# A change to a kernel

A Trainium2 kernel in Tile. Each change is traced through the code before it is run; then its result is given, and at the end why.

## The inputs

From the reference program:

~~~python
D_MODEL = 1024
BATCH = 1
SEQ = 2048
DEPTH = 1
GRID_W = 64
CTX_LEN = 256
HG_DIM = 128
HG_WIDTH = D_MODEL // 2
HG_HEADS = HG_WIDTH // HG_DIM
MLP_WIDTH = D_MODEL - HG_WIDTH
MLP_HEADS = 4
MLP_DIM = MLP_WIDTH // MLP_HEADS
MLP_CHUNK = 128
SCAN_CHUNK = 32
MIX_WIDTH = HG_WIDTH + MLP_WIDTH
PROJ_WIDTH = 5 * HG_WIDTH + 2 * MLP_WIDTH
D_FF = 2816
CONV_W = 3
EPS = 1e-6
kernel_name = "hybrid_hgrn2_gmlp_dit_prefix"
_drawn_inputs = setup_inputs
def setup_inputs(seed: int = 0) -> dict:
    key = jax.random.key(seed)
    ks = jax.random.split(key, 22)
    nrm = jax.random.normal
    L, D, F = DEPTH, D_MODEL, D_FF
    return {
        "x": nrm(ks[0], (BATCH, SEQ, D), jnp.float32),
        "c": nrm(ks[1], (BATCH, D), jnp.float32),
        "ctx": nrm(ks[2], (BATCH, CTX_LEN, D), jnp.float32),
        "c_ctx": nrm(ks[3], (D,), jnp.float32),
        "w_ada": nrm(ks[4], (L, D, 6 * D), jnp.float32) * (0.5 * D ** -0.5),
        "b_ada": nrm(ks[5], (L, 6 * D), jnp.float32) * 0.02,
        "norm_mix": 1.0 + 0.1 * nrm(ks[6], (L, D), jnp.float32),
        "norm_ffn": 1.0 + 0.1 * nrm(ks[7], (L, D), jnp.float32),
        "w_in": nrm(ks[8], (L, D, PROJ_WIDTH), jnp.float32) * D ** -0.5,
        "lb_logits_fwd": nrm(ks[9], (L, HG_WIDTH), jnp.float32),
        "lb_logits_bwd": nrm(ks[10], (L, HG_WIDTH), jnp.float32),
        "hg_norm": 1.0 + 0.1 * nrm(ks[11], (L, HG_WIDTH), jnp.float32),
        "sgu_norm_g": 1.0 + 0.1 * nrm(ks[12], (L, MLP_WIDTH), jnp.float32),
        "sgu_norm_b": 0.02 * nrm(ks[13], (L, MLP_WIDTH), jnp.float32),
        "w_spatial": nrm(ks[14], (L, MLP_HEADS, MLP_CHUNK, MLP_CHUNK), jnp.float32) * MLP_CHUNK ** -0.5,
        "b_spatial": 1.0 + 0.1 * nrm(ks[15], (L, MLP_HEADS, MLP_CHUNK), jnp.float32),
        "w_out": nrm(ks[16], (L, MIX_WIDTH, D), jnp.float32) * MIX_WIDTH ** -0.5,
        "w_up": nrm(ks[17], (L, D, 2 * F), jnp.float32) * D ** -0.5,
        "conv_w": nrm(ks[18], (L, CONV_W, CONV_W, F), jnp.float32) / CONV_W,
        "conv_b": 0.02 * nrm(ks[19], (L, F), jnp.float32),
        "w_down": nrm(ks[20], (L, F, D), jnp.float32) * F ** -0.5,
        "norm_final": 1.0 + 0.1 * nrm(ks[21], (D,), jnp.float32),
    }
def setup_inputs(seed=0):
    import zlib
    import numpy as np
    out = dict(_drawn_inputs(seed))
    spreads = {}
    factors = {'ctx': 200.0,
     'c_ctx': 123.725,
     'hg_norm': 3.737,
     'sgu_norm_g': 3.804,
     'sgu_norm_b': 25.181,
     'b_spatial': 3.641,
     'conv_b': 8.0}
    for name, (base, spread) in spreads.items():
        noise = np.random.default_rng([zlib.crc32(name.encode()), seed]).standard_normal(out[name].shape)
        drawn = base * np.exp(spread * noise) if base else spread * noise
        out[name] = __import__('jax').numpy.asarray(drawn.astype(out[name].dtype))
    for name, factor in factors.items():
        out[name] = (out[name] * factor).astype(out[name].dtype)
    return out
~~~

## The kernel

This version passes the check below. Parts that the changes do not touch are left out, as marked.

~~~python
from contextlib import ExitStack
import numpy as np
import concourse.bass as bass
from concourse import mybir
from concourse.masks import make_identity
from concourse._compat import with_exitstack
F32 = mybir.dt.float32
F32R = mybir.dt.float32r
BF16 = mybir.dt.bfloat16
U8 = mybir.dt.uint8
AF = mybir.ActivationFunctionType
ALU = mybir.AluOpType
PSUM = bass.MemoryType.PSUM
DRAM = bass.MemoryType.DRAM
P = 128
D = 1024
NK = D // P
SEQ = 2048
TH = SEQ // 2
NCH = TH // P
CTX = 256
HW = 512
NH = 4
# ... lines 24 to 29 left out
SB = 32
NB_ = LV.index(SB)
AL = 512
# ... lines 33 to 36 left out
        same = (i[:, None] // (2 * b)) == (i[None, :] // (2 * b))
        opp = (i[:, None] // b) != (i[None, :] // b)
        m.append(same & opp)
    m.append(np.eye(P, dtype=bool))
    return np.ascontiguousarray(np.stack(m, 1).reshape(P, 8 * P).astype(np.float32))
def view(t, off, dims):
    return bass.AP(t.tensor, t.offset + off, [list(t.ap[0])] + [list(d) for d in dims])
# ... lines 44 to 59 left out
def tile_trunk(ctx, tc, x, c, cx, c_ctx, w_ada, b_ada, norm_mix, norm_ffn, w_in, hg_norm, sgu_g, sgu_b,
               w_sp, b_sp, w_out, w_up, conv_w, conv_b, w_down, norm_final, masks, out):
    nc = tc.nc
    V, S, G, T = nc.vector, nc.scalar, nc.gpsimd, Tensor(nc.tensor)
    ld = nc.sync.dma_start
    st = nc.sync.dma_start
    pin = tc.keep_in_program_order
# ... lines 67 to 91 left out
    def rstd(pool, ss, n, scale, bias=EPS, keep=lambda i: i):
        r = pool.tile([P, 8], F32, tag="rs", name="rs", bufs=2)
        keep(G.tensor_scalar(out=r[:, :n], in0=ss, scalar1=scale, scalar2=bias, op0=ALU.mult, op1=ALU.add))
# ... lines 95 to 97 left out
    def split(hi, lo, raw, eng=None, keep=lambda i: i):
        keep(S.copy(hi, raw))
        (eng or G).tensor_sub(lo, raw, hi.bitcast(F32))
    def mm3(ps, lhi, llo, rhi, rlo, first, last):
        T.matmul(ps, lhi, rhi, start=first, stop=False)
        T.matmul(ps, lhi, rlo, start=False, stop=False)
        T.matmul(ps, llo, rhi, start=False, stop=last)
    class Pump:
        def __init__(self):
            self.tasks, self.soon, self.at = [], [], 0.0
        def add(self, g):
            self.tasks.append(g)
        def later(self, fn, wait):
            self.soon.append((T.t + wait, fn))
        def step(self):
            while self.tasks:
# ... lines 114 to 118 left out
                self.at = T.t + wait
# ... lines 120 to 135 left out
    hg_q, df_q, bg_q = Pump(), Pump(), Pump()
# ... lines 137 to 141 left out
    with es1:
        ps = es1.enter_context(tc.tile_pool(name="ps1", bufs=1, space=PSUM, reuse_waits="tile"))
        p1 = es1.enter_context(tc.tile_pool(name="p1", bufs=1, reuse_waits="tile"))
        pm = es1.enter_context(tc.tile_pool(name="pm", bufs=1, reuse_waits="tile"))
        pk = esk.enter_context(tc.tile_pool(name="pk", bufs=1, side="right", reuse_waits="tile"))
        ph = esh.enter_context(tc.tile_pool(name="ph", bufs=1, side="right", reuse_waits="tile"))
# ... lines 148 to 156 left out
        raws, turn = {"w": [0, 1, 2], "b": [1, 2]}, {"w": 0, "b": 0}
# ... lines 158 to 166 left out
        def split_w(key, late=False):
            if key not in w_raw:
                load_raw(key)
            raw, at = w_raw[key], w_free.pop(0)
            hi = p1.tile([P, NK, P], F32R, tag=f"whi{at}", name="whi", align_bytes=AL)
            lo = p1.tile([P, NK, P], F32R, tag=f"wlo{at}", name="wlo", align_bytes=AL)
            S.copy(hi, raw)
            def low():
                i = V.tensor_sub(lo, raw, hi.bitcast(F32))
                if late:
                    pin(i)
                del w_raw[key]
            w_late.append(low)
            if not late:
                split_low()
            return hi, lo, at
# ... lines 183 to 185 left out
        def put(dst, src, wait=2.5):
            hg_q.later(lambda: pin(st(dst, src)), wait)
        def x_sums():
            return pm.tile([P, 8], F32, tag="xss", name="xss", bufs=2)
        def x_square(xs, ss, i0=0, keep=pin):
            for i, xt in enumerate(xs):
                jk = pm.tile([P, D], BF16, tag="acc", name="xjk")
                keep(S.activation(jk, xt, AF.Square, accum_out=ss[:, i0 + i:i0 + i + 1]))
        def x_scale(xs, ss, keep=pin):
            r = rstd(pm, ss[:, :len(xs)], len(xs), 1.0 / D, keep=keep)
            for i, xt in enumerate(xs):
                keep(V.tensor_scalar(out=xt, in0=xt, scalar1=r[:, i:i + 1], scalar2=None, op0=ALU.mult))
# ... lines 198 to 203 left out
        def x_mod(pt, k, hi, lo, n, eng):
            fl = pm.tile([P, 512], F32, tag="sig", name="xfl", bufs=2)
            modulate(fl[:, :n], pt, 0, k, eng)
            split(hi, lo, fl[:, :n], V)
# ... lines 208 to 210 left out
        ld(cc[:, 0, :], c[0].rearrange("(p k) -> p k", k=8))
        ld(cc[:, 1, :], c_ctx.rearrange("(p k) -> p k", k=8))
        sg = pm.tile([P, 2, 8], F32, name="sg")
        wv = w_ada.rearrange("(p k) e -> p k e", k=8)
        wts, pa, nxt = {}, {}, {}
        pct = [bank("mi"), bank("mi"), bank("mi"), bank("sc")]
        xc = [raw_tile() for i in range(2)]
        acc = ph.tile([P, 2, 512], F32, tag="S", name="acc")
        cw = ph.tile([P, 8 * SB + 34], F32, tag="qs", name="cw")
# ... lines 220 to 222 left out
        def load_ada(g, qs=(0, 1)):
            for q in (qs,) if isinstance(qs, int) else qs:
                t = wa[g // 2][:, 4 * (g % 2) + 2 * q:4 * (g % 2) + 2 * q + 2, :]
                wts[g, q] = t.rearrange("p a (b e) -> p (a b) e", e=512)
                ld(wts[g, q], wv[:, 4 * q:4 * q + 4, g * 512:(g + 1) * 512])
        def ada_products(g, q):
            if q == 0:
                pa[g] = bank("pj")
            for k in range(4 * q, 4 * q + 4):
                i = k % 4 * SB
                T.matmul(pa[g][i:i + SB, :], c32[:, k, :], wts[g, q][:, k % 4, :], start=(q == 0), stop=(q == 1),
# ... lines 234 to 236 left out
        def ada_columns(g):
            pv = bank("pj")
            for j in range(4):
                T.matmul(pv[:, 2 * j:2 * j + 2], acc[:, g % 2, j * P:(j + 1) * P], sel, start=True, stop=True)
            sl = slice(4 * (g % 2), 4 * (g % 2) + 4)
            cols = view(pv, 0, [[1, 2], [2, 4]])
            if g < 2:
                V.tensor_add(s1[:, :, sl], cols, view(bcol, 4 * g, [[0, 2], [1, 4]]))
            else:
                V.tensor_mul(a1[:, :, sl], cols, view(nmix, 4 * (g % 2), [[0, 2], [1, 4]]))
                V.tensor_add(a1[:, :, sl], a1[:, :, sl], view(nb, 4 * (g % 2), [[0, 2], [1, 4]]))
# ... lines 248 to 251 left out
        chl = pk.tile([P, NK, CTX], F32R, tag="F", name="ch", align_bytes=AL)
        cll = ph.tile([P, NK, CTX], F32R, tag="Q", name="cl", align_bytes=AL)
        def ctx_mods(k0):
            fls = [pm.tile([P, 512], F32, tag="sig", name="xfl", bufs=2) for i in range(2)]
            def part(i, n, eng):
                modulate(fls[i][:, n * CTX:(n + 1) * CTX], pct[k0 // 2 + i][:, n * CTX:(n + 1) * CTX], 1, k0 + 2 * i + n, eng)
            def hi(i):
                S.copy(chl[:, k0 + 2 * i:k0 + 2 * i + 2, :], fls[i].rearrange("p (k c) -> p k c", c=CTX))
            def lo(i):
                k = slice(k0 + 2 * i, k0 + 2 * i + 2)
                V.tensor_sub(cll[:, k, :], fls[i].rearrange("p (k c) -> p k c", c=CTX), chl[:, k, :].bitcast(F32))
# ... lines 263 to 270 left out
        def key_tile(tag, shape=(P, TH), dtype=F32, name="K"):
            return pk.tile(list(shape), dtype, tag=tag, name=name, bufs=3 if tag == "M" else 2, align_bytes=AL)
        xg = [ph.tile([P, D], F32, tag="vt", name="xg", bufs=2) for i in range(2)]
        xg += [ph.tile([P, D], F32, tag="sgt", name="xg"), key_tile("R", name="xg")]
        x_rows = [x[i * P:(i + 1) * P, :] for i in range(2 * NCH)]
        with tc.manual_schedule():
            load_ada(2)
            for i in range(2):
                ld(xc[i], cx[0][i * P:(i + 1) * P, :])
# ... lines 280 to 285 left out
            load_raw((0, CTX))
            load_ada(1)
            load_raw((HW, CTX))
# ... lines 289 to 295 left out
            T.transpose(pv[:, :66], vr, ident[:66, :66])
# ... lines 297 to 302 left out
            ss = x_sums()
            x_square(xc, ss, keep=lambda i: i)
            x_scale(xc, ss, keep=lambda i: i)
            ada_products(0, 0)
            for k in range(NK):
                for i in range(2):
                    o = (k % 2) * 256 + i * P
                    T.transpose(pct[k // 2][:, o:o + P], xc[i][:, k * P:(k + 1) * P], ident)
# ... lines 311 to 314 left out
            load_raw((2 * HW, CTX))
            for i in range(4):
                ld(xg[i], x_rows[i])
# ... lines 318 to 320 left out
            nxt[0, CTX] = split_w((0, CTX))
            ada_products(1, 0)
            ada_columns(3)
            opened[0, 0] = bank("pj")
            w_products(opened[0, 0][:, :CTX], nxt[0, CTX], chl, cll, slice(0, CTX), 0, 4)
            nxt[HW, CTX] = split_w((HW, CTX))
            ada_products(1, 1)
# ... lines 328 to 333 stand in the diff
            for k in range(NK):
                pt = bank("mi")
                for i in range(4):
                    pin(T.transpose(pt[:, i * P:(i + 1) * P], xs[i][:, k * P:(k + 1) * P], ident))
                sl = slice(g0 * P, g0 * P + 512)
                x_mod(pt, k, xh[:, k, sl], xl[:, k, sl], 512, S if k % 2 else V)
                if k % 2:
                    yield 1.6
# ... lines 342 to 355 stand in the diff
                if i == 3:
                    x_scale(xs, ss2)
                yield w
# ... lines 359 to 364 stand in the diff
            n = 0
            for g in range(0, NCH, 2):
                for i in range(2):
                    ld(xs[i], x_rows[NCH + g + i])
                yield 6.0
                ss = x_sums()
                x_square(xs, ss)
                x_scale(xs, ss)
                yield 6.0
                for k in range(0, NK, 2):
                    pt = bank("mi")
                    for kk in range(2):
                        for i in range(2):
                            o = kk * 256 + i * P
                            pin(T.transpose(pt[:, o:o + P], xs[i][:, (k + kk) * P:(k + kk + 1) * P], ident))
# ... lines 380 to 387 left out
        def misc():
            mf = pm.tile([P, NB_, SB], F32, tag="gu", name="mf", bufs=2)
            for i in range(0, P, SB):
                ld(mf[i:i + SB], masks.rearrange("p (l j) -> p l j", j=P)[i:i + SB, :NB_, i:i + SB])
            V.tensor_copy(msk, mf)
            yield 1.0
            wsr = pm.tile([P, NH, P], F32, tag="nt", name="wsr", bufs=2)
            ld(wsr, w_sp[0].rearrange("h p q -> p h q"))
            bsb = pm.tile([P, NH, P], F32, tag="nt", name="bsb", bufs=2)
            ld(bsb, b_sp[0:1].broadcast_to([P, NH, P]))
            yield 5.0
            pv = bank("mi")
            for h in range(NH):
                T.transpose(pv[:, h * P:(h + 1) * P], wsr[:, h, :], ident)
            V.tensor_copy(wsT, pv.rearrange("p (h q) -> p h q", q=P))
            yield 2.5
            pv = bank("mi")
            for h in range(NH):
                T.matmul(pv[:, h * P:(h + 1) * P], ones, wsT[:, h, :], start=True, stop=True)
            for h in range(NH):
                V.scalar_tensor_tensor(out=rh[:, h, :], in0=pv[:, h * P:(h + 1) * P], scalar=sgb[:, h:h + 1],
                                       in1=bsb[:, h, :], op0=ALU.mult, op1=ALU.add)
            yield 0.0
        def conv_taps():
            cw = conv_w[0].rearrange("a b (f p) -> (a b f) p", p=P)
            for i in range(2):
                tr = raw_tile()[:99, :P]
                ld(tr, cw[i * 99:(i + 1) * 99, :])
                yield 5.0
                pv = bank("mi")
                T.transpose(pv[:, :99], tr, ident[:99, :99])
                V.tensor_copy(taps[:, i * 99:(i + 1) * 99], pv[:, :99])
        def level_update(arr, W, B, tot, kk):
            n = W // (2 * B)
            nb = W // B
            o = view(arr, 0, [[2 * B, n], [W + B, 2], [1, B]])
            if kk:
                t = view(tot, nb + 1, [[2, n], [-(nb + 1), 2], [0, B]])
            else:
                t = view(tot, 1, [[2, n], [nb - 1, 2], [0, B]])
            V.tensor_mul(o, o, t)
        def next_tot(tot, W, B):
            nb = W // B
            od = B in (1, 4, 16, 64)
            t2 = ph.tile([P, 2 * (W // (2 if od else 4))], F32, tag=f"T{int(od)}", name="tot")
# ... lines 433 to 435 left out
        def run_banks(banks, peek=None):
            keys = [(b[0], b[2]) for b in banks]
            tail = [(peek, 512)] if peek is not None else []
            for i, (col, n0, n, sink, pre) in enumerate(banks):
                if pre is not None:
                    pre()
                up = list(dict.fromkeys(keys[i:] + tail))
# ... lines 443 to 449 stand in the diff
                hiT, loT = (chl, cll) if n == CTX else (xh, xl)
                sl = slice(n0, n0 + n)
                k0 = 4 if (i, n0) in opened else 0
                pj = opened.pop((i, n0)) if k0 else bank("pj")
                for k in range(k0, NK):
                    if k and n == 512:
                        slot()
                        if k == 3:
                            split_low()
                        if k == 6 and len(up) > 2 and up[2] not in nxt and not w_raw:
                            load_raw(up[2])
# ... lines 461 to 463 left out
                if keys[i] not in keys[i + 1:]:
                    w_free.append(nxt.pop(keys[i])[2])
        def tile_banks(col, sink, W=TH, pre=None):
            return [(col, n0, min(512, W), sink, pre if n0 == 0 else None) for n0 in range(0, W, 512)]
        def sink_gate(F, K, d_t, d_k):
            def f(n0, n, pj):
                S.activation(F[:, d_t, n0:n0 + n], pj, AF.Sigmoid)
                S.activation(K[:, d_k, n0:n0 + n], pj, AF.Sigmoid, scale=-1.0)
            return f
        def sink_gate_x(F, KS, d):
            def f(n0, n, pj):
                S.activation(F[:, 1 - d, n0:n0 + n], pj, AF.Sigmoid)
                for h in range(2):
                    S.activation(view(KS[(d + h) % 2], n0 + h, [[2, n // 2]]), view(pj, h, [[2, n // 2]]), AF.Sigmoid,
                                 scale=-1.0)
            return f
        def level_keys(M, R, B, tot):
            nb = TH // B
            M2 = key_tile("M")
            if B == P // 2:
                n = TH // (2 * B)
                keep_, over = (0, [[2 * B, n], [1, B]]), (B, [[2 * B, n], [1, B]])
                S.copy(view(M2, *over), view(R, *over))
                for dst, at, o in ((M2, keep_, nb + 1), (R, over, 0)):
                    V.tensor_mul(view(dst, *at), view(M, *at), view(tot, o, [[2, n], [0, B]]))
                return M2
            n = TH // (4 * B)
            pin(S.copy(view(M2, B, [[4 * B, n], [1, 2 * B]]), view(R, B, [[4 * B, n], [1, 2 * B]])))
            for dst, off, step, o, o2 in ((M2, 0, 3 * B, nb + 1, 1 - nb), (R, B, B, 0, nb + 3)):
                at = (off, [[4 * B, n], [step, 2], [1, B]])
                V.tensor_mul(view(dst, *at), view(M, *at), view(tot, o, [[4, n], [o2, 2], [0, B]]))
            return M2
        def sink_v(vt):
            def f(n0, n, pj):
                vc = pm.tile([P, 512], F32, tag="vv", name="vv", bufs=2)
                S.copy(vc[:, :n], pj)
                def g():
                    pt = bank("mi")
                    for i in range(n // P):
                        T.transpose(pt[:, i * P:(i + 1) * P], vc[:, i * P:(i + 1) * P], ident)
                    S.copy(vt[:, n0:n0 + n], pt[:, :n])
                hg_q.later(g, 2.2)
            return f
        def ctx_state(h, F, K, vt):
            tot = F
# ... lines 509 to 515 stand in the diff
                    o = (2 * d + i) * P
                    T.transpose(pt[:, o:o + P], K[:, d, i * P:(i + 1) * P], ident)
            kt = ph.tile([P, 512], F32, tag="on", name="ckt", bufs=2)
            S.copy(kt, pt)
            yield 2.0
            pd = bank("mi")
            for d in range(2):
                for i in range(2):
                    o = (2 * d + i) * P
                    T.matmul(pd[:, o:o + P], kt[:, o:o + P], vt[:, i * P:(i + 1) * P], start=True, stop=True)
            for d, dst in ((0, hf[h]), (1, hb[h])):
                a, b = (0, 1) if d == 0 else (1, 0)
                t = ph.tile([P, P], F32, tag="cdh", name="cdh", bufs=2)
                S.copy(t, pd[:, (2 * d + a) * P:(2 * d + a + 1) * P])
                V.scalar_tensor_tensor(out=dst, in0=t, scalar=tot[:, 1 - d, b:b + 1],
                                       in1=pd[:, (2 * d + b) * P:(2 * d + b + 1) * P], op0=ALU.mult, op1=ALU.add)
            yield 0.0
        def need(q, what):
            while what not in done:
                if hg_q.soon:
# ... lines 536 to 568 stand in the diff
        sg_d = [dr.tile([P, TH], F32, name=f"sg{h}") for h in range(NH)]
        def sgu(hh, h):
            z, u = {}, {}
            def both(n0):
                if n0 in z and n0 in u:
                    zt = z.pop(n0)
                    G.tensor_mul(zt, zt, u.pop(n0))
# ... lines 576 to 580 left out
            def sv(n0, n, pj):
                gv = pm.tile([P, 512], F32, tag="vv", name="gv", bufs=2)
                S.activation(gv, pj, AF.Gelu)
                def ln():
                    pt = bank("mi")
                    for i in range(4):
                        T.transpose(pt[:, i * P:(i + 1) * P], gv[:, i * P:(i + 1) * P], ident)
# ... lines 588 to 600 left out
                    def mix():
                        pz = bank("mi")
                        for i in range(4):
                            T.matmul(pz[:, i * P:(i + 1) * P], nt[:, i * P:(i + 1) * P], wsT[:, h, :],
                                     start=True, stop=True)
                        V.scalar_tensor_tensor(out=nt.rearrange("p (c q) -> p c q", q=P),
                                               in0=pz.rearrange("p (c q) -> p c q", q=P), scalar=sgg[:, h:h + 1],
                                               in1=view(rh, h * P, [[0, 4], [1, P]]), op0=ALU.mult, op1=ALU.add)
                        z[n0] = nt
                        both(n0)
                    hg_q.later(rows, 3.4)
                    hg_q.later(mix, 7.0)
                hg_q.later(ln, 4.6)
            return su, sv
        def o_out(hh, h, g0, o, sg, what):
            ss = ph.tile([P, 4], F32, tag="oss", name="oss", bufs=4)
            for i in range(4):
                jk = ph.tile([P, P], BF16, tag="ojk", name="ojk", bufs=2)
                S.activation(jk, o[:, i * P:(i + 1) * P], AF.Square, accum_out=ss[:, i:i + 1])
            r = rstd(ph, ss, 4, 1.0 / P)
            def scaled():
                on = ph.tile([P, 512], F32, tag="on", name="on", bufs=2)
                V.tensor_mul(on.rearrange("p (c q) -> p c q", q=P), o.rearrange("p (c q) -> p c q", q=P),
                             view(r, 0, [[1, 4], [0, P]]))
                def gated():
                    pt = bank("mi")
                    for i in range(4):
                        T.transpose(pt[:, i * P:(i + 1) * P], on[:, i * P:(i + 1) * P], ident)
# ... lines 629 to 632 left out
                    if g0:
                        done.add(what)
                hg_q.later(gated, 2.6)
            hg_q.later(scaled, 3.2)
# ... lines 637 to 649 left out
        def hg(hh, h, its):
            F, (M, R), qs = its["F"], its["K"], its["qs"]
            kd = ph.tile([P, TH], F32, tag="T1", name="kd")
            V.tensor_add(kd, M, R)
            Q = ph.tile([P, 2, TH], F32, tag="Q", name="Q", align_bytes=AL)
            for d in range(2):
                V.tensor_mul(Q[:, d, :], qs, F[:, d, :])
            yield 6.5
            near = ph.tile([P, NCH, SB], F32, tag="near", name="near")
            def scores(key, query, w, across, dims):
                pb = bank("sc")[:, :NCH * w].rearrange("p (c t) -> p c t", t=w)
                for c in range(NCH):
                    for i in range(0, P, SB):
# ... lines 663 to 666 left out
                        T.matmul(pb[i:i + SB, c, :], key[:, c * P + i:c * P + i + SB], view(query, off, dims),
                                 start=True, stop=True, tile_position=(0, i))
                return pb
            S.copy(near, scores(kd, qs, SB, False, [[1, SB]]))
            done.add((hh, h, "diag"))
            yield 3.6
            tot = F
            sc = None
            for l, B in enumerate(LV):
                if B == SB:
                    if hh and h:
                        need(df_q, (0, h - 1, "gated"))
                    sc = ph.tile([P, NCH, P], F32, tag="S", name="sc")
                if B < SB:
# ... lines 681 to 683 left out
                    V.copy_predicated(near, view(msk, l * SB, [[0, NCH], [1, SB]]), pb)
                else:
                    pb = scores(M, Q, B, True, [[1, B]])
                    for i in range(0, P, B):
                        t = i + B - 2 * (i % (2 * B))
                        S.copy(sc[i:i + B, :, t:t + B], pb[i:i + B])
                        if B == SB:
                            S.copy(sc[i:i + B, :, i:i + B], near[i:i + B])
# ... lines 692 to 697 left out
            if (hh, h) == (1, NH - 1):
                wo_early("F")
            kt = []
            for K in (M, R):
                kt.append(key_tile("M", name="kt"))
                for g in range(0, TH, 512):
                    pt = bank("mi")
                    for i in range(4):
                        o = g + i * P
                        T.transpose(pt[:, i * P:(i + 1) * P], K[:, o:o + P], ident)
                    S.copy(kt[-1][:, g:g + 512], pt)
            if (hh, h) == (1, NH - 1):
# ... lines 710 to 712 left out
            vt = its["vt"]
            fs = ph.tile([P, NCH + 1, P], F32, tag="fs", name="fs")
            bs_ = ph.tile([P, NCH + 1, P], F32, tag="bst", name="bs_")
            for d, dst, o in ((0, fs, 1), (1, bs_, 0)):
                for g in range(0, NCH, 4):
                    pd = bank("mi")
                    for i in range(4):
                        sl = slice((g + i) * P, (g + i + 1) * P)
                        T.matmul(pd[:, i * P:(i + 1) * P], kt[d][:, sl], vt[:, sl], start=True, stop=True)
# ... lines 722 to 751 left out
            Qb = key_tile("M", name="Qb")
# ... lines 753 to 780 left out
                t = pk.tile([P, 2, D], F32R, tag="F", name="wo", align_bytes=AL)
# ... lines 782 to 784 left out
        def ada_blocks():
            todo = [(e, k) for e in range(8) for k in range(0, 8, 2)]
            wts, accs = [], []
            def load(i):
                if i < len(todo):
# ... lines 790 to 792 left out
                    pin(ld(wt, w_ada[:, col:col + 512].rearrange("(p k) e -> p k e", k=8)[:, k:k + 2, :]))
                    wts.append(wt)
            def open_sum(e):
                if e < 8:
                    accs.append(pm.tile([P, 512], F32, tag="acc", name="acc"))
                    G.memset(accs[0], 0.0)
                    pin(ld(accs[0][0:1, :], b_ada[0:1, 2 * D + e * 512:2 * D + e * 512 + 512]))
# ... lines 800 to 803 left out
            for n, (e, k) in enumerate(todo):
# ... lines 805 to 817 left out
                if e in (0, 1, 6, 7):
                    T.matmul(pa[:1, :], ones[:, :1], acc, start=True, stop=True)
# ... lines 820 to 822 left out
                else:
                    for j in range(4):
                        T.matmul(pa[:, 2 * j:2 * j + 2], acc[:, j * P:(j + 1) * P], ones[:, :2], start=True, stop=True)
# ... lines 826 to 833 left out
        def w_down_ops():
            todo = [(j, slice(n * 512, n * 512 + 512)) for n in range(2) for j in range(NF // 2)]
            raw_, g = [], None
            def load(i):
                if i < len(todo):
                    j, cl = todo[i]
                    raw_.append(raw_tile().rearrange("p (a c) -> p a c", a=2))
                    pin(ld(raw_[-1], w_down[2 * j * P:2 * (j + 1) * P, cl].rearrange("(a p) c -> p a c", p=P)))
            load(0)
            load(1)
            for i, (j, cl) in enumerate(todo):
                if j == 0:
                    g = pm.tile([P, 512], F32, tag="acc", name="g2")
                    pin(ld(g, g_d[1:2, cl].broadcast_to([P, 512])))
                    yield 4.0
                raw = raw_.pop(0)
                pin(V.tensor_mul(raw, raw, view(g, 0, [[0, 2], [1, 512]])))
# ... lines 851 to 855 left out
        def w_out_ops():
            todo = [(k, slice(n * 512, n * 512 + 512)) for n in range(2) for k in range(NK)]
            raw_, g = [], None
            def load(i):
                if i < len(todo):
                    k, cl = todo[i]
                    raw_.append(raw_tile())
                    pin(ld(raw_[-1][:, :512], w_out[k * P:(k + 1) * P, cl]))
            load(0)
            load(1)
            for i, (k, cl) in enumerate(todo):
                if k == 0:
                    g = pm.tile([P, 512], F32, tag="acc", name="g1")
                    pin(ld(g, g_d[0:1, cl].broadcast_to([P, 512])))
# ... lines 870 to 887 left out
        def head(hh, h):
            prev = (hh, h - 1) if h else (hh - 1, NH - 1)
            before = (hh, h - 2) if h > 1 else (hh - 1, NH - 2 + h)
            t = {}
            def pre_s():
                if hh and h:
                    need(hg_q, (*prev, "gated"))
                elif prev[0] >= 0:
                    need(hg_q, (*prev, "sgt"))
                t["sgt"] = ph.tile([P, TH], F32, tag="sgt", name="sgt")
            def pre_v():
                if before[0] >= 0:
                    need(hg_q, (*before, "end"))
                t["vt"] = ph.tile([P, TH], F32, tag="vt", name="vt", bufs=2)
            def pre_q():
                if prev[0] >= 0:
                    need(hg_q, (*prev, "diag"))
                t["qs"] = ph.tile([P, TH], F32, tag="qs", name="qs")
            def pre_g():
                if prev[0] >= 0:
                    need(hg_q, (*prev, "first"))
                else:
                    need(bg_q, "x1")
                    raws["w"] = [0]
                    bg_q.add(ada_blocks())
                    bg_q.add(conv_taps())
                    bg_q.add(w_down_ops())
                    bg_q.add(marked(w_out_ops(), "wo"))
                t["F"] = pk.tile([P, 2, TH], F32, tag="F", name="F", align_bytes=AL)
                t["K"] = [key_tile("M"), key_tile("R")]
            def post():
                hg_q.add(marked(hg(hh, h, t), (hh, h, "end")))
            ff = tile_banks(0 * HW + h * P, lambda: sink_gate_x(t["F"], t["K"], 0), TH, pre_g)
            fb = tile_banks(1 * HW + h * P, lambda: sink_gate_x(t["F"], t["K"], 1))
            def sink_g():
                f = silu(t["sgt"], 1.0)
                def g(n0, n, pj):
                    f(n0, n, pj)
                    if hh == 0 and n0:
                        def keep_():
                            pin(st(sg_d[h], t["sgt"]))
                            done.add((0, h, "sgt"))
                        hg_q.later(keep_, 2.5)
                return g
            return {"g": tile_banks(4 * HW + h * P, sink_g, TH, pre_s),
                    "t": tile_banks(2 * HW + h * P, lambda: sink_v(t["vt"]), TH, pre_v),
                    "q": tile_banks(3 * HW + h * P, lambda: silu(t["qs"], float(P) ** -0.5), TH, pre_q),
                    "b": [ff[0], fb[0], ff[1], fb[1]]}, post
# ... lines 936 to 942 stand in the diff
        def with_post(banks, post):
            col, n0, n, sink, pre = banks[0]
            def both():
                post()
                if pre is not None:
                    pre()
            return [(col, n0, n, sink, both)] + banks[1:]
# ... lines 950 to 959 left out
        def sequence(hh, names, post):
            out_ = []
            for name in names.split():
                two = [part(hh, n) for n in name.split("+")]
                out_ += with_post([b_ for pair in zip(*two) for b_ in pair], post)
                last = name == "q0" if name[1] == "0" and hh else name[0] == "b"
                post = posts[hh, int(name[1])] if last else lambda: None
            return out_, post
        xa = part(0, "g0")
        xa = [(xa[0][0], 0, 512, xa[0][3], lambda p=xa[0][4]: (need(bg_q, "x0a"), p())),
              (xa[1][0], 512, 512, xa[1][3], lambda: need(bg_q, "x0b"))]
# ... lines 971 to 977 stand in the diff
        seq += rest
        run_banks(seq, 0)
        for q in range(0, TH, 512):
            for k in range(0, NK, 2):
                ld(xh[:, k:k + 2, q:q + 512].bitcast(F32), xh_d[:, k:k + 2, q:q + 512])
                ld(xl[:, k:k + 2, q:q + 512].bitcast(F32), xl_d[:, k:k + 2, q:q + 512])
        seq, post = sequence(1, "b0 q0 t0 g0 q1 b1 t1 v0 g1 q2 b2 t2 u0 g2 q3 b3 t3 v1 g3 u1 v2 u2 v3 u3", post)
        first_o = []
        def open_wo():
            while hg_q.tasks or df_q.tasks:
                hg_q.flush()
                (hg_q if hg_q.tasks else df_q).step()
            hg_q.flush()
            bg_q.drain()
            hg_q.flush()
# ... lines 993 to 996 left out
            def load():
                raw = raw_tile().rearrange("p (k c) -> p k c", c=P)
                ld(raw, oT_d[0][:, :, 0:P])
# ... lines 1000 to 1005 left out
                split(o[:, 0], o[:, 1], raw, V, pin)
                first_o.append(o)
                yield 0.0
            bg_q.add(load())
        i = len(seq) - 4
        pre0 = seq[i][4]
        def wo_hook():
            if pre0 is not None:
                pre0()
            nxt[seq[-1][0], 512] = split_w((seq[-1][0], 512))
# ... lines 1016 to 1021 stand in the diff
    pb = ctx.enter_context(tc.tile_pool(name="pb", bufs=1, reuse_waits="tile"))
    px = esx.enter_context(tc.tile_pool(name="px", bufs=1, reuse_waits="tile"))
    ps2 = esp.enter_context(tc.tile_pool(name="ps2", bufs=1, space=PSUM, reuse_waits="tile"))
    NR = 4
    xah = pb.tile([P, NR, 4, 512], F32R, tag="xah", name="xah", align_bytes=AL)
    xal = pb.tile([P, NR - 1, 4, 512], F32R, tag="xal", name="xal", align_bytes=AL)
    def ubank():
        return ps2.tile([P, 512], F32, tag="up", name="up", bufs=4)
# ... lines 1030 to 1039 left out
    class Unit:
# ... lines 1041 to 1044 left out
        def load_half(self, k):
            col = self.f * P + (FF if self.kind == "g" else 0)
            raw = raw_tile2(self.slots[k])
            ld(raw, w_up[k * 512:(k + 1) * 512, col:col + 2 * P].rearrange("(k p) c -> p k c", p=P))
# ... lines 1049 to 1052 left out
        def prep(self, i):
# ... lines 1054 to 1060 left out
            split(hi, lo, (a11, a12, self.s2, a11, a21, a12, a22)[i])
# ... lines 1062 to 1079 left out
        at = first[n] if n < 2 else [14 * (n // 2) + 2 * i + 3 * (n % 2) for i in range(7)]
        prods += [(at[i], u, i) for i in range(7)]
    prods = [(u, i) for _, u, i in sorted(prods, key=lambda t: t[0])]
# ... lines 1083 to 1094 left out
    with tc.tile_pool(name="po", bufs=1, reuse_waits="tile") as po:
        def second_norm(hh, g0, xs, ss, bank_, first, step):
            r = rstd(px, ss, 2, 1.0 / D)
            for i in range(2):
                V.tensor_scalar(out=xs[i], in0=xs[i], scalar1=r[:, i:i + 1], scalar2=None, op0=ALU.mult)
            yield first
            cl = slice(g0 // 2 * P, g0 // 2 * P + P)
            for k in range(4):
                pt = bank_()
                for kk in range(2):
                    for i in range(2):
                        o = kk * 256 + i * P
                        T.transpose(pt[:, o:o + P], xs[i][:, (k + 4 * kk) * P:(k + 4 * kk + 1) * P], ident)
                yf = c_tile()
                fl = yf.bitcast(F32)
                for kk, dims in ((0, [[7 * P, 2], [1, P]]), (1, [[4 * P, 2], [1, P]])):
                    kq = k + 4 * kk
                    S.activation(view(fl, kk * P, dims), pt[:, kk * 256:kk * 256 + 256].rearrange("p (i c) -> p i c", c=P),
                                 AF.Identity, bias=s2[:, kq:kq + 1], scale=a2[:, kq:kq + 1])
                V.tensor_sub(fl[:, 3:5, :], view(fl, 7 * P, [[-2 * P, 2], [1, P]]), view(fl, 0, [[7 * P, 2], [1, P]]))
# ... lines 1115 to 1123 left out
                split(hi[:, a:, :], yf[:, a:7, :], fl[:, a:7, :], V)
# ... lines 1125 to 1127 left out
        tiles = [(0, g) for g in range(NCH)] + [(1, g) for g in range(NCH)]
        nt_ = len(tiles)
        def fetch_o(t):
            hh, g = tiles[t]
            raw = raw_tile2(2 * (t % 2 == 0)).rearrange("p a b -> p (a b)").rearrange("p (k c) -> p k c", c=P)
            ld(raw, oT_d[hh][:, :, g * P:(g + 1) * P])
            return raw
        def split_o(t, raw):
            o = po.tile([P, 2, NK, P], F32R, tag="o", name="o", align_bytes=AL) if t % 2 else first_o[0]()
            split(o[:, 0], o[:, 1], raw, V, pin)
            return o
        def fetch_x(t):
            xt = raw_tile2(2 if t == nt_ - 1 else 1 + 2 * (t % 2))
            ld(xt.rearrange("p a b -> p (a b)"), x[t * P:(t + 1) * P, :])
# ... lines 1142 to 1145 left out
        xs = []
        for t, (hh, g) in enumerate(tiles):
            if g % 2 == 0:
                ss = px.tile([P, 2], F32, tag="ss", name="ss", bufs=2)
# ... lines 1150 to 1160 left out
            for n in range(2):
                for k in range(NK):
                    mm3(pd[:, n, :], o[:, 0, k, :], o[:, 1, k, :], wo[k][0][:, n * 512:(n + 1) * 512],
                        wo[k][1][:, n * 512:(n + 1) * 512], k == 0, k == NK - 1)
                    bg_q.slot()
# ... lines 1166 to 1171 left out
            S.activation(pd.rearrange("p a b -> p (a b)"), xn, AF.Square, accum_out=ss[:, g % 2:g % 2 + 1])
            if t + 1 == nt_:
                units[1].load_half(1)
            xs.append(xn)
            if g % 2:
                bg_q.drain()
# ... lines 1178 to 1181 left out
                xs = []
# ... lines 1183 to 1188 left out
    B = [[xah[:, i] if i < NR else None, xal[:, i] if i < NR - 1 else None] for i in range(7)]
# ... lines 1190 to 1192 left out
        B[i][w] = yfar[:, n]
# ... lines 1194 to 1214 left out
    def conv(hh, f, e):
# ... lines 1216 to 1233 left out
        vt = v_tile()
# ... lines 1235 to 1257 left out
    def need(which, key):
        while key not in which:
            if not conv_step():
                if not back:
                    put_stores(len(prods))
                back.pop(0)
                out_v[0] -= 1
    def put_m(hh, f):
        stores.append((now[0] + 3, hh, f))
    def put_stores(n):
        while stores and stores[0][0] <= n:
            _, hh, f = stores.pop(0)
            vt = vals[hh, f]
# ... lines 1271 to 1281 left out
            t = pf.tile([P, 2 * 512], F32, tag="keep", name="keep", bufs=2)
# ... lines 1283 to 1291 left out
        c, n2, add = {1: (0, 0, u.u), 4: (1, 1, u.u3), 5: (0, 1, u.u3), 6: (1, 0, u.u)}[i]
# ... lines 1293 to 1347 left out
    for n, (u, i) in enumerate(prods):
# ... lines 1349 to 1357 left out
        if n == 11:
            bg_q.drain()
# ... lines 1360 to 1385 left out
    ps3 = ctx.enter_context(tc.tile_pool(name="ps3", bufs=1, space=PSUM, reuse_waits="tile"))
# ... lines 1387 to 1394 left out
    pd_ = ctx.enter_context(tc.tile_pool(name="pd", bufs=1, reuse_waits="tile"))
# ... lines 1396 to 1467 left out
    def square(t, ss, scale=1.0):
# ... lines 1469 to 1473 left out
        pin(V.scalar_tensor_tensor(out=t, in0=t, scalar=r, in1=nf, op0=ALU.mult, op1=ALU.mult))
# ... lines 1475 to 1484 left out
    def odd_sum(i, pd):
        o, ss = odd[i], odd_ss[i]
        pin(V.tensor_sub(o[:, 0, :], o[:, 0, :], pd))
        S.activation(pd, o[:, 0, :], AF.Square, scale=D ** -0.5, accum_out=ss[:, 0:1])
    def odd_out(i):
        o, ss = odd[i], odd_ss[i]
# ... lines 1491 to 1497 left out
        pin(V.scalar_tensor_tensor(out=o[:, 0, :], in0=o[:, 0, :], scalar=r, in1=nf[:, :512], op0=ALU.mult, op1=ALU.mult))
# ... lines 1499 to 1501 left out
    def sums_behind(q, i):
# ... lines 1503 to 1519 left out
        elif q == 5:
            def f():
                ss = pd_.tile([P, 2], F32, name=f"ess{i}")
# ... lines 1523 to 1597 left out
~~~

## The check

Each version is built for the chip and then run in the instruction-level simulator with its race detector on. The run must end, and the outputs must be finite and agree with the reference within bounds. A version can fail by a data race, a semaphore race, a deadlock, NaN or inf, wrong values, a read of memory that it has not written, or a refusal by the build. The simulator fills memory that was never written with NaN and refuses most reads of bytes that still belong to an earlier tile. Tile gives a tile its slot at its first write; tiles of one tag take their slots in the order in which the code first writes them, while other ready work may be reordered; a deadlock over slots is found when the kernel is built.

## Change 1, to the kernel above

~~~diff
--- before.py
+++ after.py
@@ -328,6 +328,8 @@
             ada_copy(1)
             ada_columns(1)
             ctx_mods(4)
+            xss = x_sums()
+            x_square(xg[:2], xss, keep=lambda i: i)
         xl = p1.tile([P, NK, TH], F32R, tag="xl", name="xl", align_bytes=AL)
         xh = p1.tile([P, NK, TH], F32R, tag="xh", name="xh", align_bytes=AL)
         def x_first(g0, xs):
@@ -342,14 +344,18 @@
         done = set()
         def x_start():
             xs = [key_tile(t, name="xk") for t in "MMMR"]
-            ss, ss2 = x_sums(), x_sums()
-            for q in range(2):
-                x_square(xg[2 * q:2 * q + 2], ss, 2 * q)
-                for i in range(2 * q, 2 * q + 2):
-                    pin(ld(xs[i], x_rows[4 + i]))
-                if q:
-                    x_scale(xg, ss)
-                yield 2.0
+            ss = x_sums()
+            x_square(xg[2:], ss)
+            yield 1.0
+            x_scale(xg[:2], xss)
+            for i in (0, 1):
+                pin(ld(xs[i], x_rows[4 + i]))
+            yield 1.0
+            x_scale(xg[2:], ss)
+            for i in (2, 3):
+                pin(ld(xs[i], x_rows[4 + i]))
+            yield 1.0
+            ss2 = x_sums()
             for i, w in enumerate(x_first(0, xg)):
                 if i in (1, 2):
                     x_square(xs[2 * i - 2:2 * i], ss2, 2 * i - 2)
@@ -359,6 +365,7 @@
             done.add("x0a")
             yield 3.0
             yield from x_first(4, xs)
+            df_q.add(marked(misc(), "misc"))
         def x_second():
             xs = [key_tile("M", name="xk2") for i in range(2)]
             sps = [key_tile(t, (P, 2, 512), F32R, "sp") for t in "MR"]
@@ -443,7 +450,7 @@
                 split_low()
                 for key in up[:2]:
                     if key not in nxt:
-                        nxt[key] = split_w(key, n == 512 and key != up[0])
+                        nxt[key] = split_w(key, raws["w"] == [0] and key != up[0])
                 if len(up) > 2 and up[2] not in w_raw and up[2] not in nxt and any(k[1] == CTX for k in up[:3]):
                     load_raw(up[2])
                 hi, lo, at = nxt[keys[i]]
@@ -509,7 +516,9 @@
             for B in LV:
                 level_update(K, CTX, B, tot, True)
                 tot = next_tot(tot, CTX, B)
-            yield 9.5
+                if B in (2, 8):
+                    yield 1.5
+            yield 4.0
             pt = bank("mi")
             for d in range(2):
                 for i in range(2):
@@ -536,33 +545,36 @@
                     hg_q.flush()
                     continue
                 assert q.tasks
+                print('%8.1f forced'%T.t, what)
                 q.step()
         def marked(g, what):
+            print('%8.1f start'%T.t, what)
             yield from g
             done.add(what)
+            print('%8.1f end'%T.t, what)
         cS = ph.tile([P, 4, CTX], F32, tag="S", name="cS")
         cf = ph.tile([P, NCH + 1, P], F32, tag="fs", name="cf")
         cb = ph.tile([P, NCH + 1, P], F32, tag="bst", name="cb")
-        sets = [(cS[:, 0:2, :], cS[:, 2:4, :], view(cb, 0, [[1, CTX]])),
+        cx_ = ph.tile([P, 2, 2, CTX], F32, tag="T1", name="cx_")
+        cn = ph.tile([P, CTX], F32, tag="near", name="cn")
+        sets = [(cx_[:, 0], cx_[:, 1], cn), (cS[:, 0:2, :], cS[:, 2:4, :], view(cb, 0, [[1, CTX]])),
                 (view(cf, 0, [[CTX, 2], [1, CTX]]), view(cf, 2 * CTX, [[CTX, 2], [1, CTX]]), view(cb, CTX, [[1, CTX]]))]
         bg_q.add(marked(x_start(), "x0b"))
-        bg_q.add(marked(misc(), "misc"))
         bg_q.add(marked(x_second(), "x1"))
         banks = []
         for h in range(NH):
-            F, K, vt = sets[h % 2]
+            F, K, vt = sets[h % 3]
             def pre(h=h):
-                if h >= 2:
-                    need(hg_q, ("ctx", h - 2))
-                if h:
-                    F, K, vt = sets[(h - 1) % 2]
-                    hg_q.add(marked(ctx_state(h - 1, F, K, vt), ("ctx", h - 1)))
+                if h == 3:
+                    need(hg_q, ("ctx", 0))
+                for i in (0, 1) if h == 2 else (2,) if h == 3 else ():
+                    hg_q.add(marked(ctx_state(i, *sets[i]), ("ctx", i)))
             banks += tile_banks(0 * HW + h * P, lambda F=F, K=K: sink_gate(F, K, 1, 0), CTX, pre)
             banks += tile_banks(1 * HW + h * P, lambda F=F, K=K: sink_gate(F, K, 0, 1), CTX)
             banks += tile_banks(2 * HW + h * P, lambda vt=vt: sink_v(vt), CTX)
         ctx_banks = banks
         def ctx_last():
-            hg_q.add(marked(ctx_state(NH - 1, *sets[1]), ("ctx", NH - 1)))
+            hg_q.add(marked(ctx_state(NH - 1, *sets[0]), ("ctx", NH - 1)))
         qb_d = [dr.tile([P, TH], F32, name=f"qb{h}") for h in range(NH)]
         op_d = [dr.tile([P, TH], F32, name=f"op{h}") for h in range(NH)]
         dh_d = [dr.tile([P, TH], F32, name=f"dh{h}") for h in range(NH)]
@@ -936,7 +948,7 @@
         def sgu_banks(hh, h):
             t = {}
             def pre():
-                need(bg_q, "misc")
+                need(df_q, "misc")
                 t["s"] = sgu(hh, h)
             cu, cv = 5 * HW + h * P, 6 * HW + h * P
             return tile_banks(cv, lambda: t["s"][1], TH, pre) + tile_banks(cu, lambda: t["s"][0])
@@ -971,7 +983,7 @@
         parts = {"c": ctx_banks, "g": xa, "v": part(0, "t0"), "q": part(0, "q0"), "s": part(0, "v0") + part(0, "u0"),
                  "t": part(0, "v1") + part(0, "u1")}
         seq = []
-        for item in "c c c c c c g c g v c v q c q s c s s c s t c t t t".split():
+        for item in "c c c c c c c c g c g v c v q c q s c s s s t t t t".split():
             seq.append(parts[item].pop(0))
         assert not any(parts.values())
         rest, post = sequence(0, "b0 g1 t1 q1 b1 g2 t2 q2 b2 g3 t3 q3 v2 b3 u2 v3+u3", ctx_last)
@@ -1016,6 +1028,7 @@
             open_wo()
         seq[i] = (*seq[i][:4], wo_hook)
         run_banks(seq)
+        print('%8.1f phase end'%T.t)
         bg_q.drain()
         hg_q.flush()
     esx, esp = ExitStack(), ExitStack()
~~~

### Trace

1. Hunks, in order.
   - `xss = x_sums()` and `x_square(xg[:2], xss, ...)` in the manual schedule: pm tag "xss" (bufs=2), "acc", `xg[0..1]`.
   - `x_start`: sums split into `xss`, `ss`, `ss2`; loads of `xs` interleaved with scaling; `misc` moves to `df_q` at its end.
   - `run_banks`: the `late` argument becomes `raws["w"] == [0] and key != up[0]`.
   - `ctx_state`: yields inside the level loop.
   - `need` and `marked`: prints.
   - `sets`: a third set in `cx_` (ph tag "T1", [P,2,2,256]) and `cn` (ph tag "near"); `sets[h % 3]`; queueing of `ctx_state` changed; `ctx_last` takes `sets[0]`.
   - `sgu_banks`: `need(df_q, "misc")`.
   - Order of the sequence of banks; a print at the phase end.

2. The "xss" slots. First writes come as ctx `ss`, `xss`, the new `ss`, `ss2`. With two slots, `ss` takes the slot of the ctx sums, whose reader `x_scale(xc, ss, ...)` stands earlier. `ss2` takes the slot of `xss`, and its first write stands after `x_scale(xg[:2], xss)`. No later tile has to overtake a reader. The columns agree: `x_square(xg[:2], xss)` writes 0 and 1, `rstd` reads `ss[:, :2]`, and `r[:, i:i+1]` uses 0 and 1. `ss2` gets columns 0:2 at i=1 and 2:4 at i=2, and all four are read at i=3. This closes.

3. `jk` is a one-slot "acc" tile in pm. The added squares follow the two ctx squares in code order, and each `jk` has no reader after its own activation. The `xg` rows were loaded by `ld(xg[i], x_rows[i])` earlier in the same schedule. The square reads them raw, and the in-place `x_scale` comes later, as data order requires. This closes.

4. `xs` keeps its first-write order, 0, 1, 2, 3, with tags M, M, M, R. `xg[3]` holds one R slot of two, and `xs[3]` takes the other. `x_second` allocates its M and R tiles behind this task in `bg_q`, as it did. This closes.

5. Can `need(df_q, "misc")` reach `assert q.tasks` with an empty queue? The task is added by the last line of `x_start`. `xa[1]` runs `need(bg_q, "x0b")`, and "x0b" is added by `marked` only after `x_start` has ended. The second "g" comes before the first "s" in the new sequence. So the task is queued when it is needed, and `q.step()` drives it to the end. This closes.

6. The `late` argument. With `raws["w"]` still [0, 1, 2], `late` is false, so `split_w` calls `split_low()` at once and `lo` is written early. After `pre_g` sets [0], the old behaviour holds for keys that are not `up[0]`. Only timing moves; `lo` has a writer before its matmul in both cases.

7. Rotation of the sets. Heads 0, 1, 2, 3 use `sets[0]`, `sets[1]`, `sets[2]`, `sets[0]`. The pre of head 2 queues `ctx_state` for 0 and 1. The pre of head 3 calls `need(hg_q, ("ctx", 0))` before its sinks write `sets[0]` again, then queues 2. `ctx_last` queues 3 on `sets[0]`. The data rotation is consistent. `cS` is split as F and K, `cf` likewise, and `cb` gives two halves of 256 columns, within its 9*128 columns.

8. The slots of the new tiles. `cx_` is `ph.tile([P, 2, 2, CTX], F32, tag="T1", ...)`, 1024 elements, 4096 bytes, equal to `kd` under the same tag. The pool is `tc.tile_pool(name="ph", bufs=1, ...)`, and the call gives no `bufs`, so "T1" has one slot. Which other tiles carry that tag while `cx_` is live? `kd` in `hg` starts after the ctx work. But `next_tot` has `od = B in (1, 4, 16, 64)` and `t2 = ph.tile(..., tag=f"T{int(od)}", name="tot")`. For a true `od` the tag is "T1".

9. `ctx_state(0, *sets[0])` by hand. `F` is `cx_[:, 0]`, `K` is `cx_[:, 1]`, and `tot = F`. The loop is `for B in LV`; the context lines call `level_update(K, CTX, B, tot, True)` and then `tot = next_tot(tot, CTX, B)` on every trip.
   - At B=1, `level_update` multiplies K in place by the totals in F, both in `cx_`.
   - Then `next_tot(F, 256, 1)` asks for a "T1" tile of 2*(256//2)=256 elements. Its slot is the one `cx_` holds, since the sinks of head 0 first wrote `cx_` earlier.
   - At B=2, `level_update` multiplies K by the B=1 totals, so it reads the new tile and writes `cx_`.
   - After the loop, `T.transpose(pt[:, o:o + P], K[:, d, i * P:(i + 1) * P], ident)` reads `cx_`, and the sinks of head 3 write it again.

10. Could the slot be freed before the totals are written? The release of a tile depends on all its accessors. The accessors of `cx_` include the K updates at B=2 and up and the transposes, all of which depend on the totals tile. The first write of the totals tile needs the release of `cx_`. So the totals wait for `cx_`, and `cx_` waits for the totals: a cycle, independent of the schedule.

11. Does it depend on the left-out definition of `LV`? Some level must be 1, 4, 16 or 64 for the tag to be "T1". `level_keys` has a case `B == P // 2`, which is 64, and the `od` tuple names levels that occur. If the first "T1" level were a later one, the final K transposes and the head 3 sinks would still be accesses of `cx_` behind it, so the cycle stands. The lines that write `t2` are left out, but a tile that is returned as `tot` and read by the next level is written there.

12. Did the earlier version avoid this? Its sets lay in "S", "fs" and "bst" only, so "T1" was free for the alternation between "T0" and "T1" in `next_tot`. The new set is the first long-lived holder of "T1" during `ctx_state`. The tag "near" for `cn` has no such clash: the only other printed "near" tile is in `hg`, and `ctx_last` is queued ahead of the first of those.

13. The remaining places. The new sequence holds twelve "c" items for 4*3 banks, two each of g, v and q, and four each of s and t, so the assertion over `parts` holds. The prints are Python at build time only.

14. Weighing. The one-slot "T1" held by `cx_`, against the "T1" totals of `next_tot`, is met when the schedule reaches the first context state, on every schedule. It is a wait over slots that the build finds as a deadlock, before any simulation. The other hunks close. The forecast is a deadlock.

Verdict before the run: it deadlocks (chance of passing: 4 in 100).

### Result

The version deadlocked.

~~~text
DeadlockException: Deadlock detected!
Tile tot_673 (needed by I-674, InstTensorTensor from kernel.py::441) is waiting for a slot of tag 'T1' of pool 'ph' (bufs=1); all of that tag's slots are held by cx__346.
Tile xk2_908 (needed by I-912, InstDMACopy from kernel.py::375) is waiting for a slot of tag 'M' of pool 'pk' (bufs=3); all of that tag's slots are held by xk_378, xk_379, xk_380.
Tile raw_1210 (needed by I-1211, InstDMACopy from kernel.py::164) is waiting for a slot of tag 'raw2' of pool 'p1' (bufs=1); all of that tag's slots are held by raw_918.
Tile whi_980 (needed by I-982, InstTensorCopy from kernel.py::173) is waiting for a slot of tag 'whi0' of pool 'p1' (bufs=1); all of that tag's slots are held by whi_704.
Tile raw_1308 (needed by I-1309, InstDMACopy from kernel.py::164) is waiting for a slot of tag 'raw0' of pool 'p1' (bufs=1); all of that tag's slots are held by raw_984.
Tile raw_1342 (needed by I-1343, InstDMACopy from kernel.py::164) is waiting for a slot of tag 'raw1' of pool 'p1' (bufs=1); all of that tag's slots are held by raw_1131.
Tile whi_1206 (needed by I-1208, InstTensorCopy from kernel.py::173) is waiting for a slot of tag 'whi1' of pool 'p1' (bufs=1); all of that tag's slots are held by whi_914.
If the tiles on a line above must be live at the same time, raise bufs= for their tag or give some of them another tag.
  line 1607, in kernel: with _tile.TileContext(nc) as tc:
~~~

## Trying a fix

Steps 8 to 10 found it: `tot_673`, needed by I-674, waits for the only 'T1' slot of 'ph', held by `cx__346`. Context totals need another tag; "on" has two slots of 2048 bytes, enough for 1024-byte totals, and holds only `ckt` during the context states.

~~~diff
--- before.py
+++ after.py
@@ -437,5 +437,7 @@
             nb = W // B
             od = B in (1, 4, 16, 64)
-            t2 = ph.tile([P, 2 * (W // (2 if od else 4))], F32, tag=f"T{int(od)}", name="tot")
+            apart = od and W == CTX
+            t2 = ph.tile([P, 2 * (W // (2 if od else 4))], F32, tag="on" if apart else f"T{int(od)}", name="tot",
+                         bufs=2 if apart else 1)
             t2 = t2[:, :nb].rearrange("p (d n) -> p d n", d=2)
             pin(V.tensor_mul(t2, tot[:, :, 0::2], tot[:, :, 1::2]))
~~~

`cx_` then keeps "T1" alone until `kd`, which follows the last context state. Totals at 1, 4, 16 and 64 alternate over the two "on" slots; each needs only releases from earlier code, and so does `kt`. No tag grows. The other six waits are likely consequences, since their instructions come later. The remaining risk is a second fault behind them or in left-out lines. Chance of passing: 82 in 100.

The patched version passed the check.

The run confirms that the context states build and finish once their totals leave "T1"; the patched version was not run on a chip. The patch cures the fault for the check and gives up no part of the change: `cx_`, `cn` and the three sets stay. That the totals come at 1, 4, 16 and 64 rests on the left-out definition of `LV`.

## Why change 1 failed

A tile's slot is freed only after all accesses of that tile. A new tile under a full one-slot tag therefore deadlocks if any of those accesses depends on it.

Before the change the context sets lay in "S", "fs" and "bst". During the context states, in the printed lines, the totals of `next_tot` then had "T1" to themselves, and the last use of each stood before the first write of the next one under that tag.

On a chip. The build stops while the instructions are being ordered, so no program exists and nothing reaches a chip.

The trace in hindsight. The forecast was right. Steps 8 to 10 decided it, and the message names the pair of tiles that they name.

Steps 9 and 11 rested on left-out lines, those that write `t2` and the definition of `LV`. The message settles the first, since `tot_673` is needed by an `InstTensorTensor`. It also shows that at least one level gives a total the tag "T1". Where step 11 falls back on accesses that only stand behind the totals, it does not by itself show a cycle: such an access must also depend on the totals, as a K update at a further level does.

The patched version keeps the split sums, the delayed `misc`, the new bank order and the rotation of three sets, and it passed with all of them. No hunk was run alone.

To carry over. When a long-lived tile is placed under an existing tag, list every other allocation of that tag, including tags computed in f-strings such as `f"T{int(od)}"`, and check whether any needs a slot while every slot is held by a tile with an access that depends on it.
